# A change to a kernel

A Trainium2 kernel in Tile. Each change is traced through the code before it is run; then its result is given, and at the end why.

## The inputs

From the reference program:

~~~python
D_MODEL = 1024
BATCH = 1
SEQ = 1024
DEPTH = 1
DEC_BATCH = 8
DEC_SEQ = 1
PAST_LEN = 8192
PAGE_SIZE = 128
RET_HEADS = 4
RET_DK = 128
RET_DV = 256
RET_QK = RET_HEADS * RET_DK
RET_V = RET_HEADS * RET_DV
GDN_HEADS = 8
GDN_DK = 128
GDN_DV = 128
GDN_QK = GDN_HEADS * GDN_DK
GDN_V = GDN_HEADS * GDN_DV
CONV_W = 4
CONV_CH = 2 * GDN_QK + GDN_V
CHUNK = 64
N_MEM = 256
X_HEADS = 4
X_HD = D_MODEL // X_HEADS
D_FF = ((8 * D_MODEL + 3 * 256 - 1) // (3 * 256)) * 256
ROPE_BASE = 10000.0
EPS = 1e-6
IN_SIZES = (RET_QK, RET_QK, RET_V, RET_V, CONV_CH, GDN_V, GDN_HEADS, GDN_HEADS, D_MODEL, D_MODEL)
D_IN = RET_QK * 2 + RET_V * 2 + CONV_CH + GDN_V + 2 * GDN_HEADS + 2 * D_MODEL
kernel_name = 'hybrid_retention_gdn_memxattn_step'
_first_inputs = setup_inputs
~~~

The reference program's inputs, by name, type and shape:

~~~text
x_prompt: float32 [1, 1024, 1024]
x_sample: float32 [8, 1, 1024]
state_ret: float32 [1, 8, 4, 128, 256]
state_gdn: float32 [1, 8, 8, 128, 128]
state_conv: float32 [1, 8, 3, 3072]
cache_mem_k: float32 [1, 8, 256, 4, 256]
cache_mem_v: float32 [1, 8, 256, 4, 256]
mem_prompt: float32 [1, 256, 1024]
norm_mix_g: float32 [1, 1024]
w_in: float32 [1, 1024, 9232]
ret_gn_g: float32 [1, 1024]
w_branch_a: float32 [1, 1024, 1024]
gdn_conv_w: float32 [1, 4, 3072]
gdn_a_log: float32 [1, 8]
gdn_dt_bias: float32 [1, 8]
gdn_norm_g: float32 [1, 128]
w_branch_b: float32 [1, 1024, 1024]
w_out: float32 [1, 1024, 1024]
norm_x_g: float32 [1, 1024]
mem_norm_g: float32 [1, 1024]
w_xq: float32 [1, 1024, 1024]
w_xk: float32 [1, 1024, 1024]
w_xv: float32 [1, 1024, 1024]
w_xo: float32 [1, 1024, 1024]
norm_ffn_g: float32 [1, 1024]
w_gate: float32 [1, 1024, 2816]
w_up: float32 [1, 1024, 2816]
w_down: float32 [1, 2816, 1024]
norm_final_g: float32 [1024]
~~~

## The kernel

This version passes the check below. Parts that the changes do not touch are left out, as marked.

~~~python
import math
from contextlib import ExitStack
import numpy as np
import concourse.bass as bass
import concourse.tile as tile
from concourse import mybir
F32 = mybir.dt.float32
F32R = mybir.dt.float32r
AF = mybir.ActivationFunctionType
ALU = mybir.AluOpType
AX = mybir.AxisListType
PSUM = bass.MemoryType.PSUM
DRAM = bass.MemoryType.DRAM
P = 128
T = 1024
NS = 8
NT = T + NS
D = 1024
KT = D // P
BLK = NT // 3
BLOCKS = [(0, BLK), (BLK, 2 * BLK), (2 * BLK, NT)]
NFF = 22
H = NT // 2
# ... lines 24 to 26 left out
RH, RV = 4, 256
GH = 8
NCH = T // P
# ... lines 30 to 34 left out
T_RQ, T_RK, T_RV, T_RG, T_GQ, T_GK, T_GV, T_Z, T_GA, T_GB = 0, 4, 8, 16, 24, 32, 40, 48, 56, 64
C_TRIU, C_MSK, C_E32, C_B32, C_DEC = 0, 128, 192, 448, 452
def constants():
# ... lines 38 to 53 left out
    pos = np.concatenate([np.arange(T), np.full(NS, PAST)]).astype(np.float32)
# ... lines 55 to 61 left out
def pvec(v):
    return v.reshape(-1, P).T
def layout(i):
    a = {k: np.asarray(v) for k, v in i.items()}
    w_in = a["w_in"][0]
    x_t = np.concatenate([a["x_prompt"][0], a["x_sample"][:, 0]], 0).T
    cst, rot, _, _ = constants()
    d = {
# ... lines 70 to 72 left out
        "memT": a["mem_prompt"][0].T.reshape(KT, P, NMEM).transpose(1, 0, 2),
# ... lines 74 to 103 left out
def unlayout(r):
    y = r["yT"].transpose(2, 1, 0).reshape(NT, D)
    kv = [r[n].transpose(2, 1, 0).reshape(1, 1, NMEM, 4, 256) for n in ("o_kT", "o_vT")]
    return (
        y[:T].reshape(1, T, D),
        y[T:].reshape(NS, 1, D),
# ... lines 110 to 118 left out
def build(tc, io):
    nc = tc.nc
    ve, se, ge = nc.vector, nc.scalar, nc.gpsimd
    now = [0.0]
    class te:
        def count(rhs, along=1):
            now[0] += int(np.prod(rhs.shape[1:])) * (1 if rhs.dtype == F32R else 4) / (2400 * along)
# ... lines 126 to 131 left out
    _, _, GAM, GAMC = constants()
    dma = nc.sync.dma_start
    with ExitStack() as es:
        def pool(name, bufs=1, space=None, side=None, stack=es):
            kw = {} if space is None else {"space": space}
            if space is PSUM:
                kw["reuse_waits"] = "tile"
            if side is not None:
                kw["side"] = side
            if space is None:
                kw["reuse_waits"] = "tile"
            return stack.enter_context(tc.tile_pool(name=name, bufs=bufs, **kw))
        cp = pool("cp")
        wp = pool("wp", 2)
# ... lines 146 to 170 left out
        dma(out=gains, in_=io["gains"])
# ... lines 172 to 183 left out
        rsB = cp.tile([P, NT], F32, name="rsB", tag="rsB")
        def r1tile(name, dt=F32R):
            return r1p.tile([P, NT], dt, name=name, tag="r1")
        def split(hi, lo, src, scale=None):
            if scale is None:
                se.activation(hi, src, AF.Copy)
                return ve.tensor_tensor(lo, src, hi.bitcast(F32), op=ALU.subtract)
            else:
                se.activation(hi, src, AF.Copy, scale=scale)
                ve.scalar_tensor_tensor(lo, src, scale, hi.bitcast(F32), op0=ALU.mult, op1=ALU.subtract)
        wlo = [ve]
        stage = [wp]
        def staging():
            stage.append(stage.pop(0))
            return stage[-1].tile([P, KT, P], F32, name="wf", tag="wf", bufs=1)
        def wsplit(src, kt=KT, m=P):
            wf = staging()[:, :kt, :m]
# ... lines 201 to 207 stand in the diff
            threads.append([now[0], gen, None])
        def step(t):
            r = next(t[1], 0)
            if r == 0:
                threads.remove(t)
            elif isinstance(r, str):
                t[2] = r
            else:
                t[0] = now[0] + r
        def ready(t):
            return t[2] is None or t[2] in done
        def tick():
            for t in list(threads):
                if t[0] <= now[0] and ready(t):
                    t[2] = None
                    step(t)
        def need(part):
            while part not in done:
                now[0] = max(now[0], min(t[0] for t in threads if ready(t)))
                tick()
        def mm3(out, wh, wl, xh, xl, cols, kt, m=P, along=True):
            for k in range(kt):
                if along:
                    tick()
                te.matmul(out, lhsT=wh[:, k, :m], rhs=xh[k][:, cols], start=k == 0, stop=False)
                te.matmul(out, lhsT=wh[:, k, :m], rhs=xl[k][:, cols], start=False, stop=False)
                last = te.matmul(out, lhsT=wl[:, k, :m], rhs=xh[k][:, cols], start=False, stop=k == kt - 1)
            return last
        def dense(src, xh, xl, evac, kt=KT, m=P, blocks=BLOCKS, ps=pd):
            wh, wl = wsplit(src, kt, m)
            for a, b in blocks:
                pt = ps()
                last = mm3(pt[:m, :b - a], wh, wl, xh, xl, slice(a, b), kt, m, ps is pd)
                evac(pt[:m, :b - a], a, b)
            return last
        def scaled(dst):
            def f(pt, a, b):
                ve.tensor_tensor(dst[:pt.shape[0], a:b], pt, rsB[:pt.shape[0], a:b], op=ALU.mult)
# ... lines 246 to 260 left out
        gcum, neg, ekh, egl, beta = (lp.tile([P, GH, NCH], F32, name=n) for n in ("gcum", "neg", "ekh", "egl", "beta"))
        bs, egs = (lp.tile([NS, GH], F32, name=n) for n in ("bs", "egs"))
        gr_d = dr.tile([GC, P], F32, name="gr_d")
        bd = [dr.tile([P, T], F32, name=f"bd{h}") for h in range(GH)]
        ad = dr.tile([P, 8, T], F32, name="ad")
# ... lines 266 to 272 left out
        x2d = [dr.tile([P, NT], F32, name=f"x2d{m}") for m in range(KT)]
        sb = lp.tile([P, 2, KT, NS], F32, name="sb")
        stored = [None]
        def load(out, in_, behind):
            if behind:
                with tc.issue_after(stored[0].ins):
                    dma(out=out, in_=in_)
            else:
                dma(out=out, in_=in_)
        def side_evac(tl, dst, silu=False, tanh=False, keep=None):
# ... lines 283 to 289 stand in the diff
                    ve.scalar_tensor_tensor(e[:, :n], th[:, :n], 1.0, e[:, :n], op0=ALU.add, op1=ALU.mult)
                if tanh:
                    se.activation(e[:, :n], e[:, :n], AF.Tanh, scale=0.5)
                if keep is not None and b > T:
                    ge.tensor_copy(keep, e[:, T - a:n])
                stored[0] = dma(out=dst[:, a:b], in_=e[:, :n])
            return f
        def side(tl, dst, **kw):
            dense(io["w_in"][tl], xh, xl, side_evac(tl, dst, **kw))
        gst = ExitStack()
        ga = pool("ga", 1, stack=gst)
        gp = pool("gp", 1, stack=gst)
        W = T + 4 * NS
        def gtile(tag, name, bufs=1, w=512):
            return (ga if tag in ("q", "v", "th") else gp).tile([P, w], F32, name=name, tag=tag, bufs=bufs)
        stage.append(gp)
        wa = wsplit(io["w_ab"], m=16)
        xs = []
        def load_x(k):
            t = gtile("k", f"xs{k}", 2, NT) if k % 2 else ga.tile([P, W + 3], F32, name=f"xs{k}", tag="pre", bufs=2)
# ... lines 310 to 316 left out
        smalls = gtile("Ab", "smalls", 1, 1024)
# ... lines 318 to 324 left out
        dma(out=adt, in_=io["adt"].partition_broadcast(P))
        dma(out=ident, in_=io["cst"][:, :P])
        dma(out=cst, in_=io["cst"][:, P:P + C_DEC])
        pts = [(pd(), pd(), pst()), (pst(), po(), pf())]
        sq = gtile("q", "xsq", 1, NT)
        for k in range(KT):
            for a, b in [(0, NT)] if k else BLOCKS:
                split(xh[k][:, a:b], xl[k][:, a:b], xs[k][:, a:b], gains[:, G_MIX, k:k + 1])
            s = ga.tile([P, W], F32, name=f"xsq{k}", tag="cy")[:, :NT] if k % 2 else gtile("v", f"xsq{k}", 1, NT) if k else sq
# ... lines 334 to 336 left out
            for pt, (wh, wl), m in zip(pts, (wa, ws), (16, P)):
                for w, x in ((wh, xh), (wh, xl), (wl, xh)):
                    for p, (a, b) in zip(pt, BLOCKS):
                        te.matmul(p[:m, :b - a], lhsT=w[:, k, :m], rhs=x[k][:, a:b], start=k == 0 and w is wh and x is xh,
                                  stop=k == KT - 1 and w is wl)
        rsnorm(rsB, sq, D, BLOCKS)
        ab = gtile("v", "ab", 1, NT)[:16]
        fa, fs = scaled(ab), side_evac(T_RQ, rqkd[:, 0], keep=qkr[:, 0])
        for pt, f, m in zip(pts, (fa, fs), (16, P)):
            for p, (a, b) in zip(pt, BLOCKS):
                f(p[:m, :b - a], a, b)
        pt = pi("pab")
        for c in range(NCH):
            te.transpose(pt[:, c * 16:c * 16 + 16], ab[:, c * P:(c + 1) * P], ident[:16, :16])
        te.transpose(pt[:NS, 128:144], ab[:, T:NT], ident[:16, :16])
# ... lines 352 to 360 left out
        se.activation(tb, bbv, AF.Exp, scale=-1.0)
        ve.tensor_scalar(tb, tb, 1.0, None, op0=ALU.add)
        ve.reciprocal(tb, tb)
        ve.tensor_tensor(u1, aav, adt[:, 8:16].unsqueeze(1).to_broadcast([P, 9, 8]), op=ALU.add)
        se.activation(gg, u1, AF.Abs)
        se.activation(gg, gg, AF.Exp, scale=-1.0)
        se.activation(ea, adt[:, 0:8], AF.Exp)
        se.activation(gg, gg, AF.Ln, bias=c_one)
        ve.scalar_tensor_tensor(gg, u1, 0.0, gg, op0=ALU.max, op1=ALU.add)
        ve.scalar_tensor_tensor(gg, gg, -1.0, ea.unsqueeze(1).to_broadcast([P, 9, 8]), op0=ALU.mult, op1=ALU.mult)
# ... lines 371 to 376 left out
        pt = pi("pg")
# ... lines 378 to 383 left out
        ve.tensor_tensor(fl(ekh), gl, fl(gcum), op=ALU.subtract)
        se.activation(fl(ekh), fl(ekh), AF.Exp)
        se.activation(fl(egl), gl, AF.Exp)
        se.activation(fl(neg), fl(gcum), AF.Exp)
        ve.tensor_scalar(fl(neg), fl(neg), -1.0, None, op0=ALU.mult)
        pt = pi("pgr")
# ... lines 390 to 392 left out
        dma(out=gr_d, in_=gr)
# ... lines 394 to 396 left out
        def bc(ap):
            return ap.unsqueeze(1).to_broadcast(U4)
        def bcol(ap):
            return ap.unsqueeze(2).to_broadcast(U4)
        cw = ga.tile([P, 24, 4], F32, name="cw")
        dma(out=cw, in_=io["conv_w"])
        sc = ga.tile([P, 24, NS, 4], F32, name="sc")
        dma(out=sc, in_=io["st_conv"])
        oc = ga.tile([P, 24, 3], F32, name="oc")
        gg5 = cp.tile([P, 1], F32, name="gg5")
        dma(out=gg5, in_=io["gdn_g"])
        ve.tensor_scalar(gg5, gg5, 0.5, None, op0=ALU.mult)
        qs, ks, vs, zs = (lp.tile([P, GH, NS], F32, name=n) for n in ("qs", "ks", "vs", "zs"))
        def conv_in(tl, name):
            pre = ga.tile([P, W + 3], F32, name=f"pre{name}", tag="pre", bufs=2)
            ch = tl - T_GQ
            ge.memset(pre[:, 0:3], 0.0)
            smp = pre[:, T + 3:].rearrange("p (b i) -> p b i", i=4)
# ... lines 415 to 423 stand in the diff
            return pre
        def conv_silu(tl, pre, dst, name):
            ch = tl - T_GQ
            cy = ga.tile([P, W], F32, name=f"cy{name}", tag="cy", bufs=1)
            se.activation(cy, pre[:, 0:W], AF.Copy, scale=cw[:, ch, 0:1])
            for i in range(1, 4):
                ve.scalar_tensor_tensor(cy, pre[:, i:i + W], cw[:, ch, i:i + 1], cy, op0=ALU.mult, op1=ALU.add)
            th = gtile("th", f"th0{name}", 1, 544)
            se.activation(th[:, :512], cy[:, :512], AF.Tanh, scale=0.5)
            ve.scalar_tensor_tensor(dst[:, :512], th[:, :512], 1.0, cy[:, :512], op0=ALU.add, op1=ALU.mult)
            th = gtile("th", f"th1{name}", 1, 544)
            se.activation(th[:, :544], cy[:, 512:], AF.Tanh, scale=0.5)
            ve.scalar_tensor_tensor(dst[:, 512:T], th[:, :512], 1.0, cy[:, 512:T], op0=ALU.add, op1=ALU.mult)
            ve.scalar_tensor_tensor(dst[:, T:], th[:, 512:544].rearrange("p (b i) -> p b i", i=4)[:, :, 3], 1.0,
                                    cy[:, T:].rearrange("p (b i) -> p b i", i=4)[:, :, 3], op0=ALU.add, op1=ALU.mult)
        pres = {}
        def gdn_front(h):
            def conv(n, tl, bufs=1):
                yield f"in {n}{h}"
                t = gtile(n, f"g{n}{h}", bufs, NT)
                conv_silu(tl, pres[n], t, f"{n}{h}")
                done.add(f"conv {n}{h}")
# ... lines 446 to 450 left out
            decay = [gdn_decay(h, u) for u in range(2)]
            k = yield from conv("k", T_GK + h, 2)
            ge.tensor_copy(ks[:, h], k[:, T:])
            yield 10.0
            sc8 = gp.tile([P, 4, NCH], F32, name=f"sc{h}", tag="sc8", bufs=2)
            for u in range(2):
                gdn_kk(h, u, k, decay[u][2], sc8)
                yield 0.2
            rb = sc8[:, 3]
# ... lines 460 to 469 stand in the diff
                yield f"outs {h - 2}"
            sqq = gtile("sqq", f"sqq{h}", 2, T)
            se.activation(sqq, q[:, :T], AF.Square, scale=P * EPS ** 0.5)
            heads[h][4].append(sqq)
            yield 10.0
            for u in range(2):
                gdn_qk(h, u, q, k, *decay[u][:2])
                yield 0.2
            v = yield from conv("v", T_GV + h)
            ge.tensor_scalar(vs[:, h], v[:, T:], 0.5, None, op0=ALU.mult)
# ... lines 480 to 482 left out
            for u in range(2):
                heads[h][4].append((yield from gdn_kv(h, u, k, v, rb)))
            done.add(f"front {h}")
            if h == GH - 1:
                sqs = gtile("th", "sqs", 1, 544)[:, :2 * GH * NS].rearrange("p (j h b) -> p j h b", j=2, h=GH)
                for j, t in enumerate((ks, qs)):
                    ge.tensor_tensor(sqs[:, j], t, t, op=ALU.mult)
                yield 4.0
                pt = pf("pn")[:, :2 * GH * NS].rearrange("p (j h b) -> p j h b", j=2, h=GH)
                te.matmul(pt, lhsT=ones, rhs=sqs, start=True, stop=True)
                se.activation(sqs[:, 0], pt[:, 0], AF.Ln, bias=c_4eps)
                se.activation(sqs[:, 1], pt[:, 1], AF.Ln, scale=float(P), bias=c_512eps)
                se.activation(sqs, sqs, AF.Exp, scale=-0.5)
# ... lines 496 to 509 stand in the diff
                spawn(gdn_outs(h - 1))
            yield f"front {h}"
            S = None
            for u in range(2):
                S, o = yield from gdn_chain(h, u, (*units[u][:2], *kv[u + 1], k, nb, Us[u]), S)
                late.setdefault(h, []).append(o)
            dma(out=io["o_sgdn"][h], in_=S)
            done.add(f"chain {h}")
        def gdn_decay(h, u):
            n = f"{h}_{u}"
            hc = slice(4 * u, 4 * u + 4)
            A = gtile("A", f"A{n}", 2)
            qe = gtile("qe", f"qe{n}", 4)
            dg = gtile("dg", f"dg{n}", 4)
            dma(out=qe, in_=gr_d[h * NCH + 4 * u:h * NCH + 4 * u + 4].rearrange("c t -> (c t)").partition_broadcast(P))
            ge.tensor_tensor(v4(A), v4(qe), bcol(gcum[:, h, hc]), op=ALU.subtract)
# ... lines 526 to 530 left out
        def gdn_kk(h, u, k, A, sc8):
            n = f"{h}_{u}"
            hc = slice(4 * u, 4 * u + 4)
            sl = lambda c: k[:, u * 512 + c * P:u * 512 + (c + 1) * P]
            ss, b2, nb = (sc8[:, j, hc] for j in range(3))
# ... lines 536 to 538 left out
            dq = gtile("th", f"dq{n}", 1, 544)[:, :512]
# ... lines 540 to 544 left out
            for c in range(4):
                s = slice(c * P, (c + 1) * P)
                ve.scalar_tensor_tensor(A[:, s], pt[:, s], b2[:, c:c + 1], A[:, s], op0=ALU.mult, op1=ALU.mult)
            ve.tensor_tensor(nb, b2, neg[:, h, hc], op=ALU.mult)
# ... lines 549 to 555 left out
        def gdn_kv(h, u, k, v, rb):
# ... lines 557 to 560 left out
            kh = gtile("kh", f"kh{n}", 2)
            bv = gtile("bv", f"bv{n}", 2)
# ... lines 563 to 565 left out
            for c in range(4):
                se.activation(cc(kh, c), cc(pt, c), AF.Copy, scale=ekh[:, h, c0 + c:c0 + c + 1])
            yield 0.5
            pt = pi("ptv")
            for c in range(4):
                te.transpose(cc(pt, c), sl(v, c), ident)
            ve.tensor_tensor(v4(bv), v4(pt), bcol(rb[:, c0:c0 + 4]), op=ALU.mult)
            yield 2.0
            return kh, bv
        def gdn_solve32(h, As):
            scr = dr.tile([NCH, 4, 32, 32], F32, name=f"scr{h}")
            for u in range(2):
# ... lines 578 to 599 stand in the diff
            As, Us = [t[2] for t in units], [gtile("U", f"U{h}_{u}", 2) for u in range(2)]
            Tm = [gtile("Tm", f"Tm{h}_{u}", 2) for u in range(2)]
            T32 = gp.tile([P, NCH, 32], F32, name=f"T32{h}", tag="X32")
            ve.transpose(T32.rearrange("p c i -> p (c i)"), U32.rearrange("p c i -> p (c i)"))
            for u in range(2):
                for dst, src in ((Us[u], U32), (Tm[u], T32)):
                    ge.tensor_tensor(dst.rearrange("p (c b i) -> p c b i", c=4, b=4), src[:, 4 * u:4 * u + 4].unsqueeze(2).to_broadcast(sh),
                                     cst[:, C_B32:C_B32 + 4].unsqueeze(1).unsqueeze(3).to_broadcast(sh), op=ALU.mult)
            yield 8.0
            for lv in range(2):
                odd = lambda t: t.rearrange("p (c g e i) -> p c g e i", c=4, g=2 - lv, e=2)[:, :, :, 1]
                r = 64 if lv else 96
                G = [None] * 2
                for u in range(2):
                    pt = pi("pl1")
                    for c in range(4):
# ... lines 616 to 622 stand in the diff
                    yield 1.2
                for u in range(2):
                    pt = pi("pl2")
                    for c in range(4):
                        te.matmul(pt[:r, c * 64:(c + 1) * 64], lhsT=cc(Tm[u], c)[:r, :r], rhs=G[u][:, c * 64:(c + 1) * 64], start=True, stop=True)
                    ve.tensor_tensor(odd(Us[u])[:r], odd(Us[u])[:r], pt[:r, :256].rearrange("p (c g i) -> p c g i", c=4, g=2 - lv), op=ALU.subtract)
                    if lv == 0:
                        ve.transpose(v4(Tm[u])[32:64, :, 0:32], v4(Us[u])[0:32, :, 32:64])
                    yield 1.2
            return Us
        def gdn_chain(h, u, unit, S):
            qe, qk, kh, bv, k, nb, U = unit
            pot = po("pot")
            for c in range(4):
                s = slice(c * P, (c + 1) * P)
                R = bv[:, s]
                if S is not None:
# ... lines 640 to 651 stand in the diff
                pS = pst("pS")[:, :P]
# ... lines 653 to 662 stand in the diff
                yield f"outs {h - 1}"
            oT = gtile("oT", f"oT{h}_{u}", 2)
            se.activation(oT, pot, AF.Copy)
            return S, oT
        def gdn_outs(h):
            o, n = late.pop(h), range(2)
            sqq = heads.pop(h)[4][0]
            rs = [gtile("Tm", f"os{h}_{u}", 2) for u in n]
            hi, lo = ([gp.tile([P, 512], F32R, name=f"o{t}{h}_{u}", tag=f"o{t}", bufs=2) for u in n] for t in "hl")
            for u in n:
                se.activation(rs[u], o[u], AF.Square)
                ge.tensor_tensor(rs[u], rs[u], sqq[:, u * 512:(u + 1) * 512], op=ALU.add)
                se.activation(hi[u], rs[u], AF.Copy)
                ge.tensor_tensor(lo[u], rs[u], hi[u].bitcast(F32), op=ALU.subtract)
# ... lines 677 to 683 left out
            for u in n:
# ... lines 685 to 687 left out
                z = gtile("z", f"z{h}_{u}")
# ... lines 689 to 691 left out
            done.add(f"outs {h}")
        wlo[0] = ge
        with tc.manual_schedule(engines={mybir.EngineType.PE}):
            for h in range(GH):
                if h:
                    need(f"front {h - 1}")
                spawn(gdn_front(h))
                spawn(gdn_back(h))
                for i, n in enumerate("kqv"):
# ... lines 701 to 703 left out
                    done.add(f"in {n}{h}")
# ... lines 705 to 713 left out
            for m in range(GBN):
                side(T_GB + m, tbd[m], tanh=True)
                if m == GBN - 2:
                    need(f"chain {GH - 1}")
                    spawn(gdn_outs(GH - 1))
            need(f"outs {GH - 1}")
        del threads[:]
        stage.remove(gp)
        gst.close()
        wlo[0] = ve
# ... lines 724 to 733 left out
        dma(out=rot, in_=io["rot"])
        rc = rp.tile([P, 188], F32, name="rc")
        dma(out=rc, in_=io["cst"][:, P + C_DEC:])
# ... lines 737 to 739 left out
        def rtile(tag, name, w, bufs=1):
# ... lines 741 to 750 left out
        def swapped(w, t, r):
            for o, i in ((slice(0, 64), slice(64, P)), (slice(64, P), slice(0, 64))):
                ge.tensor_tensor(w[o], t[i], r[i], op=ALU.mult)
        qkr4 = qkr.rearrange("p (j h) b -> p j h b", j=2)
        rots = [rot[:, s, T:].unsqueeze(1).unsqueeze(1).to_broadcast([P, 2, RH, NS]) for s in range(2)]
        swapped(qkw, qkr4, rots[1])
        ve.tensor_tensor(qks, qkr4, rots[0], op=ALU.mult)
        ve.tensor_tensor(qks, qks, qkw, op=ALU.add)
        qrs, krs = qks[:, 0], qks[:, 1]
        def ret_qk(h, u):
            n = f"{h}_{u}"
            cs = slice(u * 512, u * 512 + 512)
# ... lines 763 to 765 left out
            rots = [rot[:, j, cs].unsqueeze(1).to_broadcast([P, 2, 512]) for j in range(2)]
# ... lines 767 to 774 left out
        def halves(tag, name, shape, bufs=1):
            return [rp.tile(shape, F32R, name=f"{name}{t}", tag=f"{tag}{t}", bufs=bufs) for t in "hl"]
        def ret_pre(h, u, qk, v):
# ... lines 778 to 787 left out
            se.activation(qs_[0], q, AF.Copy)
            ge.tensor_tensor(qs_[1], q, qs_[0].bitcast(F32), op=ALU.subtract)
# ... lines 790 to 795 left out
            se.activation(scs[0], sc_, AF.Copy)
            ge.tensor_tensor(scs[1], sc_, scs[0].bitcast(F32), op=ALU.subtract)
# ... lines 798 to 803 left out
        def three(out, wh, wl, xh, xl, start, stop):
            te.matmul(out, lhsT=wh, rhs=xh, start=start, stop=False)
            te.matmul(out, lhsT=wh, rhs=xl, start=False, stop=False)
            te.matmul(out, lhsT=wl, rhs=xh, start=False, stop=stop)
        def ret_state(h, u, pre, S):
            n = f"{h}_{u}"
            sl = lambda t, c: [x[:, c * P:(c + 1) * P] for x in t]
            scs, q, kd, vt = pre
            S, Sp = S
            ot = rp.tile([P, 4, RV], F32, name=f"ot{n}", tag="ot")
            for c in (0, 2):
                vc = [[x[:, c + i].rearrange("p j d -> p (j d)") for x in vt] for i in range(2)]
                pS = bank("s", 1, "prS").rearrange("p (i d) -> p i d", i=2)
                for i in range(2):
                    three(pS[:, i], *sl(kd, c + i), *vc[i], True, True)
                Sps = [Sp]
                for i in range(2):
                    Sn = rtile("rS", f"rS{n}_{c + i}", RV, 2)
                    if S is None:
                        ve.tensor_copy(Sn, pS[:, i])
                    else:
                        ve.scalar_tensor_tensor(Sn, S, GAMC[h], pS[:, i], op0=ALU.mult, op1=ALU.add)
                    S = Sn
                    if u + c + i < 4:
                        Sps.append(halves("rS", f"rS{n}_{c + i}", [P, RV], 2))
                        split(*Sps[-1], S)
                yield 3.0
                po_ = po("pro").rearrange("p (i d) -> p i d", i=2)
                for i in range(2):
                    three(po_[:, i], *sl(scs, c + i), *vc[i], True, Sps[i] is None)
                    if Sps[i] is not None:
                        three(po_[:, i], *sl(q, c + i), *Sps[i], False, True)
                se.activation(ot[:, c:c + 2], po_, AF.Copy, scale=rc[:, 4 + h:5 + h])
# ... lines 837 to 841 left out
            for c in range(4):
                ve.tensor_scalar(ot[:, c], ot[:, c], mv[:, c, 0:1], mv[:, c, 1:2], op0=ALU.subtract, op1=ALU.mult)
            return (S, Sp), ot
        def ret_out(h, u, ot):
            n = f"{h}_{u}"
            cs = slice(u * 512, u * 512 + 512)
# ... lines 848 to 857 left out
        pre, outs = {}, {}
        def ret_pres():
# ... lines 860 to 863 left out
            for i, unit in enumerate(units):
                if i:
                    yield f"state {i - 1}"
                pre[i] = yield from ret_pre(*unit, qks_.pop(0), v)
                done.add(f"pre {i}")
# ... lines 869 to 872 left out
        def ret_states():
            for i, (h, u) in enumerate(units):
                yield f"pre {i}"
                if i:
                    yield f"out {i - 1}"
                S, outs[i] = yield from ret_state(h, u, pre.pop(i), S if u else (None, None))
                if u:
                    dma(out=io["o_sret"][h], in_=S[0])
                done.add(f"state {i}")
                yield 1.0
        def ret_outs():
            for i, unit in enumerate(units):
# ... lines 885 to 887 left out
                done.add(f"out {i}")
            done.add("retention")
        id8 = ident[:NS, :NS]
        def stile(tag, name, shape, bufs=1):
# ... lines 892 to 896 left out
        ve.tensor_scalar(ksc, krs, SCL, None, op0=ALU.mult)
# ... lines 898 to 914 left out
        def sample_keys():
# ... lines 916 to 937 left out
            done.add("sample keys")
        def gdn_samples(r):
# ... lines 940 to 944 left out
            done.add(f"gdn samples {r}")
            if r == 0:
                yield "gdn samples 1"
                yield from gdn_samples_out()
                done.add("gdn samples")
        def ret_samples():
# ... lines 951 to 954 left out
            done.add("ret samples")
# ... lines 956 to 959 left out
        def by_token(dst, r):
            ge.tensor_tensor(dst, kq[:, r].unsqueeze(2).to_broadcast([P, 8, NS]), own.unsqueeze(1).to_broadcast([P, 8, NS]), op=ALU.mult)
# ... lines 962 to 968 left out
        def gdn_sample(h, r):
# ... lines 970 to 972 left out
            pv, pg, vB = (pk[:, j * P:(j + 1) * P] for j in range(1, 4))
            te.transpose(pv[:NS], vs[:, h], ident)
            in_groups(pk[:, :P], ex, Si, 0, 8)
            qS, vr, vn = (stile(f"{t}{r}", f"{t}{h}", [NS, RV if r and t != "svn" else P])[:, :P] for t in ("qS", "svr", "svn"))
            gs = stile(f"gsg{r}", f"gsg{h}", [P, RV if r else P])[:, :P]
            se.activation(gs, pk[:, :P], AF.Copy)
            se.activation(vr, pv[:NS], AF.Copy)
            se.activation(Si, Si, AF.Copy, scale=egp[:, h:h + 1])
# ... lines 981 to 984 left out
            ve.scalar_tensor_tensor(vn, pg[:NS], egs[:, h:h + 1], vr, op0=ALU.mult, op1=ALU.subtract)
            ve.tensor_scalar(vn, vn, bs[:, h:h + 1], -1.0, op0=ALU.mult, op1=ALU.mult)
            se.activation(qS, pg[32:40], AF.Copy, scale=egs[:, h:h + 1])
            yield 5.0
            te.matmul(vB, lhsT=spread, rhs=vn, start=True, stop=True)
            ve.scalar_tensor_tensor(qS, vn, dots[:, h:h + 1], qS, op0=ALU.mult, op1=ALU.add)
            yield 3.0
            te.transpose(pv[:, :NS], qS, id8)
            ve.tensor_copy(oTg[:, h], pv[:, :NS])
# ... lines 994 to 997 left out
        def ret_sample(h):
            by_token(exr[:, :, 0:8], 2 * GH + RH + h)
            pk = bank("v", 1, "pks")
            pv = pk[:, 256:512]
            yield 4.0
            for j in range(2):
                te.transpose(pv[:NS, j * P:(j + 1) * P], vrs[:, 2 * h + j], ident)
            qS, vr = (stile(t, f"{t}{h}", [NS, RV]) for t in ("qS1", "svr1"))
            se.activation(vr, pv[:NS], AF.Copy)
            yield 3.5
            te.matmul(pv, lhsT=spread, rhs=vr, start=True, stop=True)
            for u in range(2):
                Si = next_state(1)
                in_groups(pk[:, :RV], exr, Si, 4 * u, 4)
                se.activation(Si, Si, AF.Copy, scale=GAM[h])
                for j in range(4):
                    ve.scalar_tensor_tensor(Si[:, j], pv, kq[:, 2 * GH + h, 4 * u + j:4 * u + j + 1], Si[:, j], op0=ALU.mult, op1=ALU.add)
# ... lines 1015 to 1017 left out
            se.activation(gs, pk[:, :RV], AF.Copy, scale=GAM[h])
            yield 2.0
            te.matmul(pk[:NS, :RV], lhsT=sel[:, :NS], rhs=gs, start=True, stop=True)
            se.activation(qS, pk[:NS, :RV], AF.Copy)
# ... lines 1022 to 1042 left out
        def ret_samples_out():
            both = lambda t: t.unsqueeze(2).to_broadcast([P, RH, 2, NS])
# ... lines 1045 to 1047 left out
            se.activation(mur, over_dv(oTr), AF.Copy, scale=1.0 / RV)
            ve.tensor_tensor(oTr, oTr, both(mur), op=ALU.subtract)
# ... lines 1050 to 1054 left out
            ve.tensor_tensor(rgs, rgs, gr5.unsqueeze(2).to_broadcast([P, KT, NS]), op=ALU.mult)
            ve.tensor_tensor(sb[:, 0], oTr.rearrange("p h j b -> p (h j) b"), rgs, op=ALU.mult)
        def split_in(src, b, name, new, f):
            hi, lo = new(f"{name}h"), new(f"{name}l")
            dma(out=f, in_=src)
            split(hi[:, :T], lo[:, :T], f)
            split(hi[:, T:], lo[:, T:], b)
# ... lines 1062 to 1068 left out
        def memory_in():
            yield "gdn samples"
            for k0 in (0, 4):
# ... lines 1072 to 1074 left out
                for k in range(k0, k0 + 4):
                    g = gains[:, G_MEM, k:k + 1]
                    ge.tensor_scalar(mhl[k], t[:, k - k0], g, None, op0=ALU.mult)
                    ve.scalar_tensor_tensor(mll[k], t[:, k - k0], g, mhl[k].bitcast(F32), op0=ALU.mult, op1=ALU.subtract)
# ... lines 1079 to 1084 left out
            done.add("memory")
        mvd = dr.tile([P, 2, T], F32, name="mvd")
        def kv(m, w, val, ps=pd):
            def f(pt, a, b):
# ... lines 1089 to 1091 left out
                if val:
# ... lines 1093 to 1096 left out
                    se.activation(v2, p2[:, :NMEM].rearrange("p (j d) -> p j d", j=2), AF.Copy)
# ... lines 1098 to 1108 left out
        with tc.manual_schedule(engines={mybir.EngineType.PE}):
            spawn(ret_states())
            spawn(ret_outs())
            spawn(ret_pres())
            spawn(sample_keys())
            for r in range(2):
                spawn(gdn_samples(r))
            spawn(memory_in())
            spawn(ret_samples())
# ... lines 1118 to 1123 left out
            wh, wl = wsplit(io["w_in"][T_GA + KT - 1])
            pts = pd(), pd(), pm()
            bh, bl = [], []
            for k in range(KT):
                tick()
                for w, x in ((wh, xh), (wh, xl), (wl, xh)):
                    for p, (a, b) in zip(pts, BLOCKS):
                        te.matmul(p[:, :b - a], lhsT=w[:, k], rhs=x[k][:, a:b], start=k == 0 and w is wh and x is xh,
                                  stop=k == KT - 1 and w is wl)
                hi, lo = split_in(bd[k], sb[:, 1, k], f"b{k}", r1tile, stile("si0", f"bf{k}", [P, T], 2))
# ... lines 1134 to 1156 left out
        with ExitStack() as st:
            sip = pool("sip", 2, stack=st)
            pa = [split_in(ad[:, k], sb[:, 0, k], f"a{k}", r2tile, sip.tile([P, T], F32, name=f"af{k}", tag="af")) for k in range(KT)]
# ... lines 1160 to 1210 left out
        rsB = cp.tile([P, NT], F32, name="rsB1", tag="rsB")
        norm = rsnorm(rsB, sqx, D, BLOCKS)
# ... lines 1213 to 1216 left out
        def memory_split(name, src, lo):
            f, hi = r1tile(f"{name}f", F32)[:, :T], r1tile(f"{name}h")[:, :T]
            dma(out=f.rearrange("p (k n) -> p k n", k=src.shape[1]) if len(src.shape) > 2 else f, in_=src)
            lo = lo.tile([P, NT], F32R, name=f"{name}l", tag="sqx" if lo is e2 else f"{name}l", bufs=1)[:, :T]
# ... lines 1221 to 1225 left out
        def xtile(tag, name, shape, bufs=1):
            return xp.tile(shape, F32, name=name, tag=tag, bufs=bufs)
        def softmax(pt, n, g, name):
# ... lines 1229 to 1235 left out
            ve.tensor_tensor(pr[:n, :g], pr[:n, :g], sm[:n, :g].unsqueeze(2).to_broadcast([n, g, NMEM]), op=ALU.mult)
            return pr
        def attn(h, q, tb):
            ph, pl = (xp.tile([P, 2, 512], F32R, name=f"P{n}{h}_{tb}", tag=f"P{n}", bufs=1) for n in "hl")
            prs = []
            for t2 in range(2):
                pt = pi("psc")
                for j in range(2):
                    c = slice(tb * 512 + t2 * 256 + j * P, tb * 512 + t2 * 256 + (j + 1) * P)
                    for d in range(2):
                        kk = 2 * h + d
                        n = slice((kk % 4) * NMEM, (kk % 4 + 1) * NMEM)
# ... lines 1248 to 1254 left out
            for d in range(2):
                pt = pi("ppv")
                for m in range(2):
                    n = slice(h * 256 + d * P, h * 256 + (d + 1) * P)
                    three(pt, *(t[:, n] for t in mem[f"v{m}"]), ph[:, m], pl[:, m], m == 0, m == 1)
                c = slice(tb * 512, tb * 512 + 512)
# ... lines 1261 to 1269 left out
        def sample_scores(h, q):
# ... lines 1271 to 1277 left out
            return softmax(pt.unsqueeze(1), P, 1, f"s{h}")
        def sample_values(h, pr):
# ... lines 1280 to 1289 left out
            se.activation(osr, pov, AF.Copy)
# ... lines 1291 to 1293 left out
            for d in range(2):
                hi, lo = (t[2 * h + d][:, T:].rearrange("p (i g) -> p g i", g=4) for t in (oh, ol))
                split(hi, lo, pt[:, d * P:(d + 1) * P].rearrange("p (g i) -> p g i", g=4)[:, :, :2])
        for h in range(4):
            q = [(r1tile(f"qh{2 * h + d}"), r1tile(f"ql{2 * h + d}"), xtile("qs", f"qs{2 * h + d}", [P, NS], 4)) for d in range(2)]
            for d in range(2):
                def f(pt, a, b, q=q[d]):
                    n = min(b, T) - a
                    e = ev.tile([P, BLK], F32, name=f"eq{2 * h + d}", tag="ev")[:, :b - a]
                    ve.scalar_tensor_tensor(e, pt, 1.0 / 16, rsB[:, a:b], op0=ALU.mult, op1=ALU.mult)
                    behind[0] = split(q[0][:, a:a + n], q[1][:, a:a + n], e[:, :n])
                    if b > T:
# ... lines 1306 to 1318 left out
        rsB = cp.tile([P, NT], F32, name="rsB2", tag="rsB")
        xr = [[[None, None] for _ in range(2)] for _ in range(2)]
        xrd = [[dr.tile([P, 4, H], F32, name=f"x2d{r}{c}") for c in range(2)] for r in range(2)]
        half = lambda c: slice(c * H, (c + 1) * H)
# ... lines 1323 to 1326 left out
        def residual_half(c):
            for m in range(KT):
# ... lines 1329 to 1331 left out
                def f(pt, a, b, m=m, r=r, j=j):
# ... lines 1333 to 1342 left out
                    se.activation(e, e, AF.Copy, scale=gains[:, G_FFN, m:m + 1])
                dense(io["w_xo"][m], oh, ol, f, blocks=[(c * H + a, c * H + b) for a, b in HALVES])
            rsnorm(rsB, sqx, D, [(c * H + a, c * H + b) for a, b in HALVES])
        def scale(r, c):
            for i in range(2):
                e = xr[r][c][i]
                ve.tensor_tensor(e, e, rsB[:, half(c)].unsqueeze(1).to_broadcast([P, 2, H]), op=ALU.mult)
# ... lines 1350 to 1367 left out
        for i in range(2):
            ve.tensor_tensor(xt3[i], xr[1][1][i], xr[0][1][i], op=ALU.subtract)
        operands(7, r2tile, [xt3[j // 2][:, j % 2] for j in range(4)])
        for i in range(2):
            ve.tensor_tensor(xr[0][1][i], xr[0][1][i], xr[0][0][i], op=ALU.subtract)
        operands(5, r2tile, quarters(0, 1))
        for i in range(2):
            ve.tensor_tensor(xr[0][1][i], xr[1][1][i], xr[0][1][i], op=ALU.subtract)
        operands(6, r1tile, quarters(0, 1))
        for i in range(2):
            ve.tensor_tensor(xr[1][0][i], xr[1][0][i], xr[0][1][i], op=ALU.subtract)
# ... lines 1379 to 1386 left out
        def ftile(tag, name, shape, bufs=1, dt=F32):
# ... lines 1388 to 1390 left out
        def wop(name):
            nop[0] += 1
            tag = ("wl", "wh", "wo")[nop[0] % 3]
            t = (ftile(tag, name, [P, KT, P], 2, F32R) if tag == "wo" else wp.tile([P, KT, P], F32R, name=name, tag=tag))
            return t[:, :4], t[:, 4:]
        def wraw(name):
            stage.append(stage.pop(0))
            return stage[-1].tile([P, KT, P], F32, name=name, tag="wf", bufs=1 if stage[-1] is wp else 3)
# ... lines 1399 to 1415 left out
        def down_weights(m, a, b):
# ... lines 1417 to 1422 left out
            ge.tensor_tensor(s2, a22, a11, op=ALU.subtract)
            ge.tensor_tensor(a21, a11, a21, op=ALU.subtract)
            ge.tensor_tensor(a12, a12, s2, op=ALU.subtract)
            stores.append((wsd[m][:, :, a:b], t[:, 1:5, :n]))
        chunks = [(m, a, min(a + 2, NK)) for m in range(4) for a in range(0, NK, 2)]
        class Pair:
            def __init__(self, ft):
# ... lines 1430 to 1434 left out
                s1, s2 = (ftile(f"S{i}", f"S{i}_{ft}", [P, 4, P]) for i in (1, 2))
                self.srcs = {1: a11, 2: a12, 3: s2, 4: a22, 5: s1, 6: s2, 7: a21}
                self.sums = {5: (s1, a21, a22, ALU.add), 6: (s2, s1, a11, ALU.subtract), 7: (a21, a11, a21, ALU.subtract),
                             3: (s2, a12, s2, ALU.subtract)}
# ... lines 1439 to 1441 left out
                self.U = [up.tile([P, BLK], F32, name=f"U{ft}_{i}", tag="ev" if ft % 2 else "gt")[:, :H // 2] for i in range(2)]
# ... lines 1443 to 1450 left out
            def product(self, p):
# ... lines 1452 to 1458 left out
                for i, (a, e) in enumerate(HALVES):
                    for k in range(4):
                        three(self.at[tag][i], (w[0][:, k], w[1][:, k]), xo[p][k], slice(a, e), first and k == 0, k == 3)
                    self.after(p, i, self.at[tag][i], slice(a, e))
                self.seen.append(p)
            def after(self, p, i, pt, s):
                t, U = self.t, self.U[i]
                s2 = slice(H + s.start, H + s.stop)
                if p == 1:
                    se.activation(U, pt, AF.Copy)
                elif p == 6:
                    ve.tensor_tensor(U, pt, U, op=ALU.add)
                    if 7 in self.seen:
                        ve.tensor_tensor(self.V[i], self.V[i], U, op=ALU.add)
                elif p == 7 and 6 not in self.seen:
                    se.activation(self.V[i], pt, AF.Copy)
                elif p == 7:
                    ve.tensor_tensor(self.V[i], pt, U, op=ALU.add)
# ... lines 1477 to 1521 left out
        rsB = cp.tile([P, NT], F32, name="rsB3", tag="rsB")
# ... lines 1523 to 1525 left out
        def slot(k, name, dt=F32R):
# ... lines 1527 to 1625 left out
def kernel(**inputs):
# ... lines 1627 to 1630 left out
    io = {n: nc.dram_tensor(n, a.shape, mybir.dt.from_np(a.dtype), kind="ExternalInput").ap() for n, a in arrays.items()}
    for n, s in OUTS.items():
        io[n] = nc.dram_tensor(n, s, F32, kind="ExternalOutput").ap()
# ... lines 1634 to 1637 left out
~~~

## The check

Each version is built for the chip and then run in the instruction-level simulator with its race detector on. The run must end, and the outputs must be finite and agree with the reference within bounds. A version can fail by a data race, a semaphore race, a deadlock, NaN or inf, wrong values, a read of memory that it has not written, or a refusal by the build. The simulator fills memory that was never written with NaN and refuses most reads of bytes that still belong to an earlier tile. Tile gives a tile its slot at its first write; tiles of one tag take their slots in the order in which the code first writes them, while other ready work may be reordered; a deadlock over slots is found when the kernel is built.

## Change 1, to the kernel above

~~~diff
--- before.py
+++ after.py
@@ -201,7 +201,8 @@
             wl, wh = (wp.tile([P, KT, P], F32R, name=n, tag=n) for n in ("wl", "wh"))
             dma(out=wf, in_=src)
             se.activation(wh[:, :kt, :m], wf, AF.Copy)
-            wlo[0].tensor_tensor(wl[:, :kt, :m], wf, wh[:, :kt, :m].bitcast(F32), op=ALU.subtract)
+            for s in (slice(0, kt // 2), slice(kt // 2, kt)) if wlo[0] is ge else (slice(0, kt),):
+                wlo[0].tensor_tensor(wl[:, s, :m], wf[:, s], wh[:, s, :m].bitcast(F32), op=ALU.subtract)
             return wh, wl
         done, threads = set(), []
         def spawn(gen):
@@ -283,7 +284,8 @@
             def f(pt, a, b):
                 n = b - a
                 e = ev.tile([P, BLK], F32, name=f"ev{tl}", tag="ev")
-                ve.tensor_tensor(e[:, :n], pt, rsB[:, a:b], op=ALU.mult)
+                with tc.high_priority():
+                    ve.tensor_tensor(e[:, :n], pt, rsB[:, a:b], op=ALU.mult)
                 if silu:
                     th = ev.tile([P, BLK], F32, name=f"eth{tl}", tag="eth", bufs=1)
                     se.activation(th[:, :n], e[:, :n], AF.Tanh, scale=0.5)
@@ -415,9 +417,10 @@
             ge.tensor_copy(smp[:, :, 0:3], sc[:, ch, :, 0:3])
             def f(pt, a, b):
                 e = min(b, T)
-                ve.tensor_tensor(pre[:, 3 + a:3 + e], pt[:, :e - a], rsB[:, a:e], op=ALU.mult)
-                if b > T:
-                    ve.tensor_tensor(smp[:, :, 3], pt[:, T - a:], rsB[:, T:], op=ALU.mult)
+                with tc.high_priority():
+                    ve.tensor_tensor(pre[:, 3 + a:3 + e], pt[:, :e - a], rsB[:, a:e], op=ALU.mult)
+                    if b > T:
+                        ve.tensor_tensor(smp[:, :, 3], pt[:, T - a:], rsB[:, T:], op=ALU.mult)
             dense(io["w_in"][tl], xh, xl, f)
             ge.tensor_copy(oc[:, ch], pre[:, T:T + 3])
             ge.tensor_copy(sc[:, ch, :, 3], smp[:, :, 3])
@@ -460,10 +463,8 @@
             se.activation(rb, sc8[:, 0], AF.Ln)
             se.activation(rb, rb, AF.Exp, scale=-0.5)
             ve.scalar_tensor_tensor(rb, rb, 0.5, beta[:, h], op0=ALU.mult, op1=ALU.mult)
-            U32 = gdn_solve32(h, [t[2] for t in decay])
-            heads[h] = decay, U32, k, sc8[:, 2], []
-            done.add(f"decay {h}")
-            solved[h] = now[0] + 50
+            heads[h] = [decay, None, k, sc8[:, 2], []]
+            spawn(gdn_solve32(h, [t[2] for t in decay]))
             q = yield from conv("q", T_GQ + h)
             ge.tensor_copy(qs[:, h], q[:, T:])
             if h > 1:
@@ -496,14 +497,12 @@
                 for j, t in enumerate((ks, qs)):
                     ve.tensor_tensor(t, t, sqs[:, j], op=ALU.mult)
         heads = {}
-        solved = {}
         late = {}
         def gdn_back(h):
             if h:
                 yield f"chain {h - 1}"
-            yield f"decay {h}"
+            yield f"solved {h}"
             units, U32, k, nb, kv = heads[h]
-            yield max(0.1, solved[h] - now[0])
             Us = yield from gdn_inverses(h, units, U32)
             done.add(f"inverses {h}")
             if h:
@@ -578,22 +577,29 @@
                 for b in range(4):
                     s = slice(32 * b, 32 * b + 32)
                     dma(out=scr[4 * u:4 * u + 4, b].rearrange("c i j -> i c j"), in_=v4(As[u])[s, :, s])
-            Ab = gp.tile([P, 32, 32], F32, name=f"Ab{h}", tag="Ab")
-            dma(out=Ab.rearrange("p i j -> p (i j)"),
+            Ai = gtile("sqq", f"Ai{h}", 2, T).rearrange("p (i j) -> p i j", i=32)
+            dma(out=Ai.rearrange("p i j -> p (i j)"),
                 in_=scr.rearrange("c b i j -> (c b) (i j)").unsqueeze(1).to_broadcast([32, 4, 1024]))
             X = gp.tile([P, 8, 32], F32, name=f"X32{h}", tag="X32")
             tm = gp.tile([P, 8, 32], F32, name=f"tm32{h}", tag="tm32")
             ve.tensor_copy(X.rearrange("p j i -> p (j i)"), cst[:, C_E32:C_E32 + 256])
+            yield 8.0
+            Ab = gp.tile([P, 32, 32], F32, name=f"Ab{h}", tag="Ab")
+            se.activation(Ab, Ai.rearrange("p i j -> p j i"), AF.Copy)
+            yield 1.5
             for j in range(31):
                 w = 31 - j
-                ve.tensor_tensor(tm[:, :, :w], Ab[:, j + 1:, j].unsqueeze(1).to_broadcast([P, 8, w]),
+                ve.tensor_tensor(tm[:, :, :w], Ab[:, j, j + 1:].unsqueeze(1).to_broadcast([P, 8, w]),
                                  X[:, :, j:j + 1].to_broadcast([P, 8, w]), op=ALU.mult)
                 ve.tensor_tensor(X[:, :, j + 1:], X[:, :, j + 1:], tm[:, :, :w], op=ALU.subtract)
+                yield 1.3 if j < 12 else 0.9 if j < 22 else 0.6
             xsc = dr.tile([NCH, P, 32], F32, name=f"xsc{h}")
             dma(out=xsc.rearrange("c (b g j) i -> (c b g) (j i)", b=4, g=4), in_=X.rearrange("p j i -> p (j i)"))
             U = gp.tile([P, NCH, 32], F32, name=f"U32{h}", tag="U32")
             dma(out=U, in_=xsc.rearrange("c p i -> p c i"))
-            return U
+            heads[h][1] = U
+            yield 8.0
+            done.add(f"solved {h}")
         def gdn_inverses(h, units, U32):
             cc = lambda t, c: t[:, c * P:(c + 1) * P]
             sh = [P, 4, 4, 32]
@@ -616,7 +622,8 @@
                         te.matmul(pt[:r, c * 64:(c + 1) * 64], lhsT=cc(As[u], c)[:, :r], rhs=odd(Us[u])[:, c], start=True, stop=True)
                     G[u] = gtile("G", f"G{h}_{u}_{lv}", 2, 256)[:r]
                     if lv:
-                        ve.tensor_copy(G[u], pt[:r, :256])
+                        with tc.high_priority():
+                            ve.tensor_copy(G[u], pt[:r, :256])
                     else:
                         ve.tensor_tensor(G[u].rearrange("p (c i) -> p c i", c=4), pt[:r, :256].rearrange("p (c i) -> p c i", c=4),
                                          cst[:r, C_MSK:C_MSK + 64].unsqueeze(1).to_broadcast([r, 4, 64]), op=ALU.mult)
@@ -640,12 +647,14 @@
                     pv = pst("pkS")[:, :P]
                     te.matmul(pv, lhsT=k[:, u * 512 + c * P:u * 512 + (c + 1) * P], rhs=S, start=True, stop=True)
                     R = gp.tile([P, P], F32, name=f"R{h}_{u}_{c}", tag="R", bufs=2)
-                    ve.scalar_tensor_tensor(R, pv, nb[:, 4 * u + c:4 * u + c + 1], bv[:, s], op0=ALU.mult, op1=ALU.add)
+                    with tc.high_priority():
+                        ve.scalar_tensor_tensor(R, pv, nb[:, 4 * u + c:4 * u + c + 1], bv[:, s], op0=ALU.mult, op1=ALU.add)
                     yield HOP if h < GH - 1 else HOP_END
                 pv = pst("pv")[:, :P]
                 te.matmul(pv, lhsT=U[:, s], rhs=R, start=True, stop=True)
                 vn = gp.tile([P, P], F32, name=f"vn{h}_{u}_{c}", tag="vn", bufs=2)
-                ve.tensor_copy(vn, pv)
+                with tc.high_priority():
+                    ve.tensor_copy(vn, pv)
                 if S is not None:
                     te.matmul(pot[:, s], lhsT=S, rhs=qe[:, s], start=True, stop=False)
                 yield HOP if h < GH - 1 else HOP_END
@@ -653,10 +662,11 @@
                 te.matmul(pS, lhsT=kh[:, s], rhs=vn, start=True, stop=True)
                 te.matmul(pot[:, s], lhsT=vn, rhs=qk[:, s], start=S is None, stop=True)
                 Sn = gp.tile([P, P], F32, name=f"S{h}_{u}_{c}", tag="S", bufs=2)
-                if S is None:
-                    ve.tensor_copy(Sn, pS)
-                else:
-                    ve.scalar_tensor_tensor(Sn, S, egl[:, h, 4 * u + c:4 * u + c + 1], pS, op0=ALU.mult, op1=ALU.add)
+                with tc.high_priority():
+                    if S is None:
+                        ve.tensor_copy(Sn, pS)
+                    else:
+                        ve.scalar_tensor_tensor(Sn, S, egl[:, h, 4 * u + c:4 * u + c + 1], pS, op0=ALU.mult, op1=ALU.add)
                 S = Sn
                 yield HOP if h < GH - 1 else HOP_END
             if h:
~~~

### Trace

1. Hunks in order.
 - `wsplit`: the low-part subtract is cut into two `kt` halves on the GpSimd path. Touches `wl`, `wf`, `wh`.
 - `side_evac`, `conv_in.f`: PSUM evacuations go under `tc.high_priority()`.
 - `gdn_front`: `gdn_solve32` is spawned, not called; `heads[h]` becomes a list with `None` at index 1; "decay h" and `solved` disappear.
 - `gdn_back`: waits on `solved {h}`.
 - `gdn_solve32`: becomes a generator; input goes to `Ai` (tag "sqq", 2 slots, width T), ScalarE transposes it into `Ab`, loop indices are swapped, yields are added.
 - `gdn_inverses`, `gdn_chain`: high priority on the `G` (for `lv` = 1), `R`, `vn` and `Sn` evacuations.

2. `wsplit`. With kt = 8 the slices are 0:4 and 4:8, which cover all of `wl[:, :8, :m]`. On the VectorE path the single slice is 0:kt. The operands `wf[:, s]`, `wh[:, s, :m]` and `wl[:, s, :m]` agree at [128, 4, m], all in SBUF, so GpSimd may use them. `wlo[0] is ge` holds only between `wlo[0] = ge` and `wlo[0] = ve`. Both halves are written before `mm3` traces its reads, so every k of `wl` has a writer. Closed by the slice pair.

3. High priority. The wrapped instructions keep their operands. Does raised priority let a reader overtake a writer? Tile tracks the dependencies, and priority only picks among ready instructions. `smp[:, :, 3]` and `pre[:, 3+a:3+e]` have the same writers as before. The PE order is fixed by `manual_schedule`, and none of the wrapped instructions is on PE. All are VectorE operations with at most one PSUM input: `pt` with `rsB`, `pv` with `bv`, `pS` with `S`. The Trainium skill's page on PSUM limits a VectorE instruction to one PSUM tensor input, and that holds. The definition of `tc.high_priority` is not printed; nothing shown speaks against it.

4. Generator mechanics. `spawn(gdn_solve32(...))` appends `[now, gen, None]`. `tick` walks `list(threads)`, so a spawn inside a step is safe. `step` uses `next(t[1], 0)`; numeric yields re-arm at `now + r`, and exhaustion returns 0 and removes the thread. The body's first part is traced at its first step, and no yield there is 0.

5. `heads`. It is `[decay, None, k, sc8[:, 2], []]`; `heads[h][1] = U` comes before `done.add("solved h")`. `gdn_back` unpacks only after `solved h`, so `U32` is not `None`. `kv` is the same list object to which `sqq` and two `(kh, bv)` pairs are appended; `kv[u + 1]` is read after `yield f"front {h}"`. `heads.pop(h)[4][0]` is still `sqq`. Does anything printed still wait on "decay h"? Only `gdn_back` did, and it was changed. Some lines of the front and the main loop are left out.

6. Index algebra. Before: `Ab[p, i, j]` with column `Ab[:, j+1:, j]`. Now `Ai[p, i, j]` holds the same bytes: 1024 floats in a width-T tile, T = 1024. The activation writes `Ab[p, j, i] = Ai[p, i, j]`.
 - j = 0: `Ab[:, 0, 1:]` is A[1..31, 0], w = 31.
 - j = 15: `Ab[:, 15, 16:]`, w = 16.
 - j = 30: `Ab[:, 30, 31:]`, w = 1.
 Values and shapes match the old ones. The ScalarE copy is SBUF to SBUF on 128 partitions with F32 throughout. All of `Ab` is written before the first read.

7. Slots of tag "sqq": two. First-write order is Ai0, sqq0, Ai1, sqq1, Ai2, and so on. Ai0 takes one slot and sqq0 the other; Ai1 takes Ai0's after the transpose; sqq1 takes Ai1's. Ai2 then finds sqq0 and sqq1, and must have sqq0 released by `gdn_outs(0)`. That coroutine is spawned in `gdn_back(1)` after "inverses 1". Can Ai2's wait close a cycle?

8. PE work that depends on Ai2 begins in `gdn_inverses(2)`, after "chain 1". `gdn_chain` for h = 1 has `yield f"outs {h - 1}"`, so outs 0 is fully traced by then. On this path the PE order is safe. sqq2 comes after `yield f"outs {h - 2}"`, also safe.

9. A sharper path goes through tag "X32", one slot, shared by `X{h}` and `T32{h}`. `X2` is first written by a `tensor_copy` from `cst`, which does not need Ai2. If that copy is traced before `T32` of head 1, T32_1 waits for X2's release, X2 waits for Ai2, Ai2 waits for outs 0, and the `rs` tiles of outs 0 follow `Tm1` of inverses 1 in tag "Tm", which needs T32_1. That would be a deadlock. So the question is whether solve 2 can start before inverses 1.

10. Inverses 1 starts at the later of `solved 1` and "chain 0". From its spawn, solve 1 takes 8 + 1.5 + 12·1.3 + 10·0.9 + 9·0.6 + 8, which is 47.5, plus tick overshoot. One k trip is 3·344/2400 = 0.43, so overshoot averages near 0.2 over some 34 yields: about 55 in all.

11. Solve 2 starts one head period after solve 1. A dense tile costs 24·1032/2400 = 10.3. There are 72 input tiles; the RQ0 tile comes earlier, and the printed tail does GBN of the GB tiles after the head loop. If most of the rest fall within eight heads, that is around seven tiles, some 70, plus the F32 matmuls at four times the rate. The head loop's body is partly left out, so the exact period cannot be formed, but the printed k, q and v alone give 31 before those additions.

12. The chain side: inverses take 8 + 8·1.2, near 18, and the chain is up to 24 `HOP` yields, whose value is not shown. At a HOP below about 2, back(h) fits within the period. `need(f"front {h - 1}")` with the front's `outs {h - 2}` wait holds heads back further. Thus T32_1 comes before X2 on the likely timing, by a margin of some tens of microseconds. The path stays a possibility, not a finding.

13. Other one-slot tags. `Ab{h+1}` follows `Ab{h}`, whose readers are all traced before `solved h`. `U32` of h+1 waits for the inverses of h, but X's release depends on the `xsc` store, not on U32, so T32_h is not held by it. `tm32` lives only inside one solve. "th" and "Tm" are unchanged. Space does not grow, since the "sqq" slots already have width T.

14. DRAM: `scr` and `xsc` are per-head tiles whose accesses Tile tracks, so moving the reads later loses no order.

15. Weighing: values, dependencies and legality close. The only substantive risk is the X32/sqq slot cycle of step 9, which needs a head period shorter than the solve or the back chain. The riskiest new access is Ai{h} in the "sqq" slots, closed for the PE order by `yield f"outs {h - 1}"` in `gdn_chain`. The forecast is a pass, with deadlock as the alternative.

Verdict before the run: it passes the check (chance of passing: 72 in 100).

### Result

The version deadlocked.

~~~text
DeadlockException: Deadlock detected!
Tile z0_1_2638 (needed by I-2639, InstDMACopy from kernel.py::699) is waiting for a slot of tag 'z' of pool 'gp' (bufs=1); all of that tag's slots are held by z0_0_2632.
Tile Ai1_1823 (needed by I-1824, InstDMACopy from kernel.py::581) is waiting for a slot of tag 'sqq' of pool 'gp' (bufs=2); all of that tag's slots are held by sqq0_880, sqq1_1812.
Tile A2_0_2473 (needed by I-2477, InstTensorTensor from kernel.py::524) is waiting for a slot of tag 'A' of pool 'gp' (bufs=2); all of that tag's slots are held by A1_0_1605, A1_1_1614.
Tile prev2_3038 (needed by I-3039, InstMemset from kernel.py::415) is waiting for a slot of tag 'pre' of pool 'ga' (bufs=2); all of that tag's slots are held by prek2_2405, preq2_2756.
Tile wf_3041 (needed by I-3044, InstDMACopy from kernel.py::202) is waiting for a slot of tag 'wf' (without tag= or offset=, a tile's tag is its name) of pool 'gp' (bufs=1); all of that tag's slots are held by wf_2759.
Tile wh_2761 (needed by I-2763, InstActivation from kernel.py::203) is waiting for a slot of tag 'wh' (without tag= or offset=, a tile's tag is its name) of pool 'wp' (bufs=2); all of that tag's slots are held by wh_2410, wh_2559.
Tile qe3_0_3629 (needed by I-3631, InstDMACopy from kernel.py::523) is waiting for a slot of tag 'qe' of pool 'gp' (bufs=4); all of that tag's slots are held by qe1_0_1606, qe1_1_1615, qe2_0_2474, qe2_1_2483.
Tile wf_3164 (needed by I-3167, InstDMACopy from kernel.py::202) is waiting for a slot of tag 'wf' (without tag= or offset=, a tile's tag is its name) of pool 'wp' (bufs=1); all of that tag's slots are held by wf_2872.
If the tiles on a line above must be live at the same time, raise bufs= for their tag or give some of them another tag.
  line 1644, in kernel: with tile.TileContext(nc, schedule_with_timeline_sim=True) as tc:
~~~

## Trying a fix

The line for `Ai1_1823` says that both slots of tag 'sqq' are held by `sqq0_880` and `sqq1_1812`. `spawn(gdn_solve32(...))` only appends a thread. `gdn_front(1)` stands earlier in `threads`, so if "in q1" is done the next `tick` resumes it first, and it writes `sqq1` before solve 1 writes `Ai1`. A slot then needs the reads of `gdn_outs(0)` or `gdn_outs(1)`. Outs 0 is spawned after inverses 1, and its `rs` tiles follow `Tm1` in tag "Tm"; those need `U` of solve 1, hence `Ai1`. The spawn line set it off. A repair must write `Ai{h}` before `sqq{h}` in every head. Tracing the solve up to its first yield inside the front fixes that order without another slot; a yield after the spawn would not, as the front still goes first.

~~~diff
--- before.py
+++ after.py
@@ -465,5 +465,7 @@
             ve.scalar_tensor_tensor(rb, rb, 0.5, beta[:, h], op0=ALU.mult, op1=ALU.mult)
             heads[h] = [decay, None, k, sc8[:, 2], []]
-            spawn(gdn_solve32(h, [t[2] for t in decay]))
+            solve = gdn_solve32(h, [t[2] for t in decay])
+            first = next(solve)
+            threads.append([now[0] + first, solve, None])
             q = yield from conv("q", T_GQ + h)
             ge.tensor_copy(qs[:, h], q[:, T:])
~~~

`Ai1` now takes the slot beside `sqq0`, the ScalarE transpose frees it, and `sqq1` follows. For head 2 the message numbers outs 0 (`z0_0_2632`) before q2's `preq2_2756`, so `sqq0` should be released in time. No tile or byte is added. Were `X{h}`, which is written slightly earlier, to precede `T32{h-1}` in a later head, that would close another cycle. The numbers for heads 1 and 2 suggest a margin, so a pass is likelier. Chance of passing: 73 in 100.

The patched version passed the check.

The run confirms that tracing the solve's first part before `sqq{h}` removes this deadlock. The pass, not repeated on a chip, does not isolate the "Tm" link. The patch cures the fault, adds no wait on outs and keeps the transposition and the spawned rest. "a yield after the spawn would not" is wrong here: even when the front resumes first from such a yield, it stops again at `conv`'s `yield f"in {n}{h}"`, and the solve steps in the same `tick`, before the front writes `sqq{h}`. "A repair must write `Ai{h}` before `sqq{h}` in every head" is too strict: a third slot or a tag of its own for `Ai{h}`, if space allowed, would break this cycle too, and head 0 finds both slots free in either order. What `conv` does after its `done.add` stands in left-out lines, but the numbers `sqq1_1812` and `Ai1_1823` bear out that the front went first. The order of `X{h}` and `T32{h-1}` rests on left-out lines.

## Why change 1 failed

The deciding rule is the stated check's: a slot is given at first write, in code order within a tag. The order in which the coroutines are traced is that code order, so which thread `tick` steps first decides which tile gets the slot.

Before the change, the solve ran inside the front, ahead of `sqq`, and `Ab` had a tag apart from "sqq", so the solve's input waited for no reader in `gdn_outs`.

On a chip. The build stops while the instructions are being ordered, so no program exists and nothing reaches a chip.

The trace in hindsight. Step 7 went wrong: "First-write order is Ai0, sqq0, Ai1, sqq1" was assumed. The thread order that the try gives allows the reverse, because the `outs {h - 2}` wait applies only for `h > 1`. That order had to be tried.

Step 7 had the release point right, but tested it for Ai2 only. Step 8 weighed PE order, whereas the printed reader of `sqq0` is a GpSimd add. Step 13 passed over "Tm" as "unchanged", though it puts `rs` of head 0 behind head 1's inverses.

Step 15 was false in calling the X32/sqq cycle of step 9 the only substantive risk, and in taking `yield f"outs {h - 1}"` as closing the `Ai` access: that wait comes after inverses 1, which already need `Ai1`. Step 9's X32 cycle is not in the message. The patched version keeps both shared tags, and its pass shows that no such cycle closed in that run.

To carry over. When a call becomes a spawned coroutine and its tile joins a shared tag, write out the first-write order with the spawner resuming before the new thread. Then ask whether the release of each older holder depends on that coroutine, including through a second shared tag.
